# A change to a kernel

A Trainium2 kernel in raw Bass for eight cores. Each change is traced through the code before it is run; then its result is given, and at the end why.

## The inputs

From the reference program:

~~~python
D_MODEL = 1024
BATCH = 16
SEQ = 256
DEPTH = 2
DEC_BATCH = 8
DEC_SEQ = 2048
PAST_LEN = 256
GRID_W = 64
N_CONV_LAYERS = (DEPTH + 1) // 2
N_ATTN_LAYERS = DEPTH // 2
SC_WIDTH = D_MODEL // 2
SC_KERNEL = 3
CF_WIDTH = D_MODEL // 2
CF_KERNEL = 31
GQA_HEADS = 8
GQA_KV_HEADS = 2
GQA_HEAD_DIM = 64
MLA_HEADS = 8
MLA_Q_LORA = 384
MLA_KV_LORA = 256
MLA_NOPE = 64
MLA_ROPE = 32
MLA_V = 64
FFN_HIDDEN = ((8 * D_MODEL // 3 + 255) // 256) * 256
ROPE_THETA = 10000.0
NORM_EPS = 1e-6
Q_BLOCK = 128
N_MOD = 6
CONV_IN = 3 * SC_WIDTH + 2 * CF_WIDTH
CONV_MIX = SC_WIDTH + CF_WIDTH
GQA_Q = GQA_HEADS * GQA_HEAD_DIM
GQA_KV = GQA_KV_HEADS * GQA_HEAD_DIM
ATTN_IN = GQA_Q + 2 * GQA_KV + MLA_Q_LORA + MLA_KV_LORA + MLA_ROPE
ATTN_MIX = GQA_Q + MLA_HEADS * MLA_V
def setup_inputs(seed: int = 0) -> dict:
    key = jax.random.key(seed)
    ks = iter(jax.random.split(key, 40))
    f32 = jnp.float32
    def nrm(shape, scale=1.0):
        return jax.random.normal(next(ks), shape, f32) * scale
    def gain(shape):
        return 1.0 + nrm(shape, 0.05)
    na, nc = N_ATTN_LAYERS, N_CONV_LAYERS
    return {
        "x_prompt": nrm((BATCH, SEQ, D_MODEL)),
        "x_sample": nrm((DEC_BATCH, DEC_SEQ, D_MODEL)),
        "cache_gqa_k": nrm((DEC_BATCH, na, PAST_LEN, GQA_KV_HEADS, GQA_HEAD_DIM)),
        "cache_gqa_v": nrm((DEC_BATCH, na, PAST_LEN, GQA_KV_HEADS, GQA_HEAD_DIM)),
        "cache_mla_ckv": nrm((DEC_BATCH, na, PAST_LEN, MLA_KV_LORA)),
        "cache_mla_krope": nrm((DEC_BATCH, na, PAST_LEN, MLA_ROPE)),
        "c": nrm((DEC_BATCH, D_MODEL)),
        "c_ctx": nrm((D_MODEL,)),
        "ada_w": nrm((DEPTH, D_MODEL, N_MOD * D_MODEL), 0.5 * D_MODEL ** -0.5),
        "ada_b": nrm((DEPTH, N_MOD * D_MODEL), 0.02),
        "norm_pre": gain((DEPTH, 2, D_MODEL)),
        "norm_post": gain((DEPTH, 2, D_MODEL)),
        "conv_w_in": nrm((nc, D_MODEL, CONV_IN), D_MODEL ** -0.5),
        "conv_sc_w": nrm((nc, SC_KERNEL, SC_WIDTH), SC_KERNEL ** -0.5),
        "conv_cf_b_in": nrm((nc, 2 * CF_WIDTH), 0.02),
        "conv_cf_dw_w": nrm((nc, CF_KERNEL, CF_WIDTH), CF_KERNEL ** -0.5),
        "conv_cf_dw_b": nrm((nc, CF_WIDTH), 0.02),
        "conv_cf_ln_g": gain((nc, CF_WIDTH)),
        "conv_cf_ln_b": nrm((nc, CF_WIDTH), 0.02),
        "conv_w_out": nrm((nc, CONV_MIX, D_MODEL), CONV_MIX ** -0.5),
        "conv_b_out": nrm((nc, D_MODEL), 0.02),
        "attn_w_in": nrm((na, D_MODEL, ATTN_IN), D_MODEL ** -0.5),
        "attn_q_norm": gain((na, GQA_HEAD_DIM)),
        "attn_k_norm": gain((na, GQA_HEAD_DIM)),
        "attn_q_a_norm": gain((na, MLA_Q_LORA)),
        "attn_w_q_b": nrm((na, MLA_Q_LORA, MLA_HEADS * (MLA_NOPE + MLA_ROPE)), MLA_Q_LORA ** -0.5),
        "attn_kv_a_norm": gain((na, MLA_KV_LORA)),
        "attn_w_kv_b": nrm((na, MLA_KV_LORA, MLA_HEADS * (MLA_NOPE + MLA_V)), MLA_KV_LORA ** -0.5),
        "attn_w_out": nrm((na, ATTN_MIX, D_MODEL), ATTN_MIX ** -0.5),
        "ffn_w_gate": nrm((DEPTH, D_MODEL, FFN_HIDDEN), D_MODEL ** -0.5),
        "ffn_w_up": nrm((DEPTH, D_MODEL, FFN_HIDDEN), D_MODEL ** -0.5),
        "ffn_w_down": nrm((DEPTH, FFN_HIDDEN, D_MODEL), FFN_HIDDEN ** -0.5),
    }
~~~

## The kernel

This version passes the check below. Parts that the changes do not touch are left out, as marked.

~~~python
import numpy as np
import concourse.bass as bass
import concourse.mybir as mybir
from concourse.bass_utils import run_bass_kernel_spmd
F32 = mybir.dt.float32
BF16 = mybir.dt.bfloat16
AF = mybir.ActivationFunctionType
ALU = mybir.AluOpType
D = 1024
NS = 2048
NP_ = 512
NT = NS + NP_
FF = 2816
NHC = FF // 128
EPS = 1e-6
THETA = 10000.0
NK = 256 + NT
ARENA0 = 16512
ARENA1 = 229344
PADS31 = [15 + 512 * i for i in range(4)] + [2078, 2349]
PADS3 = [1 + 512 * i for i in range(4)] + [2050, 2307]
FFN_GROUPS = [[(0, 0, 512, 0), (512, 512, 512, 0), (2048, 1024, 256, 1)],
              [(1024, 0, 512, 0), (1536, 512, 512, 0), (2304, 1024, 256, 1)]]
ATT_BLOCKS = [(gt, gi, lt, n, v) for gi, g in enumerate(FFN_GROUPS) for (gt, lt, n, v) in g]
LAT_BLOCKS = [b for b in ATT_BLOCKS if b[4] == 0]
CTX_BLOCKS = [b for b in ATT_BLOCKS if b[4] == 1]
CONV_BLOCKS = LAT_BLOCKS + CTX_BLOCKS
SWAP16 = [(i + 16) % 32 for i in range(32)]
SWAP8 = [i + 8 if i % 16 < 8 else i - 8 for i in range(32)]
def _heads():
    for who in ("g", "m"):
        for p in range(4):
            for blk in LAT_BLOCKS[:2] + [None] + LAT_BLOCKS[2:]:
                for hh in range(2):
                    yield who, p, 2 * p + hh, blk
HEADS = list(_heads())
LAT_NO = {b[0]: i for i, b in enumerate(LAT_BLOCKS)}
UNITS = []
# ... lines 39 to 45 left out
LAST_UNIT = {_u[0]: _n for _n, _u in enumerate(UNITS)}
FIRST_UNIT = {_u[0]: _n for _n, _u in reversed(list(enumerate(UNITS)))}
PREP = {}
# ... lines 49 to 52 left out
COLS = {}
NCOL = 0
# ... lines 55 to 59 left out
def _rope_consts():
# ... lines 61 to 64 left out
    for half in (32, 16):
        C = np.zeros((128, NS), np.float64)
        S = np.zeros((128, NS), np.float64)
# ... lines 68 to 77 left out
class Sig:
    def __init__(self, nc, name, marks):
        self.h = nc.alloc_semaphore(name)
        self.name = name
        self.n = 0
        self.known = marks.get(name)
        self.mine = {}
    def inc(self, key, by=1):
        self.n += by
        self.mine[key] = self.n
        return self.h, by
    def at(self, key):
        return self.h, (0 if self.known is None else self.known[key])
class Banks:
    def __init__(self, ids, book, of):
        self.ids = ids
        self.i = 0
        self.book = book
        self.of = of
        self.free = []
    def take(self, key, sig, sig_key, width=1):
        at = self.i % len(self.ids)
        b = self.ids[at]
        self.i += width
        self.free = []
        for k in range(b, b + width):
            if k in self.book and self.book[k] not in self.free:
                self.free.append(self.book[k])
            self.book[k] = (sig, sig_key)
        self.of[key] = b
        return b
class Riders:
    def __init__(self):
        self.queue = ([], [])
        self.live = []
        self.since = [0, 0]
        self.need = [0, 0]
        self.done = [0, 0]
    def push(self, gen, gap, lane=0):
        self.queue[lane].append((gen, gap))
    def tick(self, times=1):
        for _ in range(times):
            for lane in range(2):
                if self.queue[lane] and self.since[lane] >= self.need[lane]:
                    gen, self.need[lane] = self.queue[lane].pop(0)
                    self.live.append((gen, lane))
                    self.since[lane] = 0
                self.since[lane] += 1
            for gen, lane in list(self.live):
                if next(gen, "end") == "end":
                    self.live.remove((gen, lane))
                    self.done[lane] += 1
    def drain(self, upto=None):
        while (self.queue[0] or self.queue[1] or self.live) if upto is None else self.done[0] < upto:
            self.tick()
def idle(ticks):
    for _ in range(ticks):
        yield
def build_pass(marks):
    nc = bass.Bass("TRN2", target_bir_lowering=False)
    def din(name, shape):
        return nc.dram_tensor(name, list(shape), F32, kind="ExternalInput").ap()
    def dout(name, shape):
        return nc.dram_tensor(name, list(shape), F32, kind="ExternalOutput").ap()
# ... lines 142 to 167 left out
    nk_d = dout("nk", [128, NP_])
    nv_d = dout("nv", [128, 4, 128])
    nckv_d = dout("nckv", [128, 2, NP_])
    nkr_d = dout("nkr", [32, NP_])
    x_scr = nc.dram_tensor("x_scr", [3, 128, 8 * NT], F32).ap()
    def x_block(t, gt, n):
        return t[:, 8 * gt:8 * (gt + n)].rearrange("p (c n) -> p c n", c=8)
# ... lines 175 to 177 left out
    def sb(name, shape, dt, at=None):
        n_sb[0] += 1
        n = (int(np.prod(shape[1:])) * size[dt] + 63) // 64 * 64
        o = off[0] if at is None else at
        if at is None:
            off[0] += n
        assert o + n <= ARENA1, (name, o + n)
        return nc.alloc_sbuf_tensor_at("%s_%d" % (name, n_sb[0]), list(shape), dt, offset=o)
# ... lines 186 to 202 left out
    tmpf = [sb("tmpf%d" % i, [128, 512], F32) for i in range(4)]
# ... lines 204 to 207 left out
    krf = sb("krf", [128, 512], F32, at=S0 + 4096)
    P0 = off[0]
    iot = sb("iot", [128, 128], F32, at=P0)
    HB = [sb("HB%d" % i, [128, 8, 1280], BF16, at=P0 + i * 20480) for i in range(2)]
# ... lines 212 to 231 left out
    QM = HB
    o += 2 * 20480
    QG = [sb("QG%d" % i, [128, 4, 1280], BF16, at=o + i * 10240) for i in range(2)]
    rk = [sb("rk%d" % j, [128, 512], F32, at=o + j * 2048) for j in range(4)]
    vout = sb("vout", [128, 4, 128], F32, at=o + 8192)
    kout = sb("kout", [128, NP_], F32, at=o + 10240)
    ckvo = sb("ckvo", [128, 2, NP_], F32, at=o + 12288)
    o += 2 * 10240
    KG = sb("KG", [128, 4, NK], BF16, at=o)
    oKG = [sb("oKG%d" % i, [128, 4, 1280], BF16, at=o + i * 10240) for i in range(2)]; o += 4 * NK * 2
    VG = sb("VG", [128, 22, 192], BF16, at=o)
    wout1 = sb("wout1", [128, 8, D], BF16, at=o - 4 * NK * 2 + 20480); o += 22 * 192 * 2
    ckvT = sb("ckvT", [128, 2, NK], BF16, at=o); o += 2 * NK * 2
    KM = [sb("KM%d" % i, [96, NK], BF16, at=o + i * NK * 2) for i in range(4)]
# ... lines 246 to 256 left out
    nsw = [sb("nsw%d" % i, [128, 512], F32, at=NSW0 + i * 2048) for i in range(2)]
    o = X0
    VM = [sb("VM%d" % i, [128, 22, 192], BF16, at=o + i * 8448) for i in range(2)]; o += 2 * 8448
# ... lines 260 to 265 left out
    def cat1(kc, grp, lt, n):
        return QG[grp][:, kc, lt:lt + n] if kc < 4 else QM[grp][:, 2 * (kc - 4), lt:lt + n]
    def o1(c, grp, lt, n):
        return QM[grp][:, 2 * c + 1, lt:lt + n] if c < 4 else oKG[grp][:, c - 4, lt:lt + n]
    psum = nc.alloc_psum_tensor("psum", [128, 8, 512], F32)
    ps = [psum[:, i, :] for i in range(8)]
    book, of = {}, {}
    bk = Banks(range(6), book, of)
# ... lines 274 to 280 left out
    def cv(name, i=0):
        return colv[:, COLS[name] + i:COLS[name] + i + 1]
    def A_(l, s, c, v):
        return Acoef[:, l, s, c, v:v + 1]
    def B_(l, s, c, v):
        return mod[:, l, 3 * s * 8 + c, v:v + 1]
    def G_(l, s, c, v):
        return Gcoef[:, l, s, c, v:v + 1]
    sigs = []
    def sig(name):
        s = Sig(nc, name, marks)
        sigs.append(s)
        return s
# ... lines 294 to 341 left out
    km = sig("k_projected")
    ks = sig("k_stats_summed")
    ka = sig("k_act")
    kd = sig("k_dve")
# ... lines 346 to 348 left out
    o_st = sig("cache_out_stored")
# ... lines 350 to 355 left out
    qac = sig("q_act")
    qd = sig("q_dve")
# ... lines 358 to 370 left out
    for sub_layer, after in (((0, 0), (0, 1)), ((0, 1), (1, 0)), ((1, 0), (1, 1)), ((1, 1), None)):
# ... lines 372 to 374 left out
    GAP = {}
# ... lines 376 to 385 left out
    N_BEFORE = (6 + 6, 6 + 6 + 6 + 6)
    n_in = len(CONV_BLOCKS)
    def ada_slot(ng):
        return ng if ng < 8 else ng % 4
    def gap(no):
        return GAP[jobs[no][0]]
    def down_steps(l, gi):
        g = FFN_GROUPS[gi]
        if (l, gi) == (1, 1):
            return [(nch, [g[0], g[2]]) for nch in range(8)] + [(nch, [g[1]]) for nch in range(8)]
        return [(nch, g) for nch in range(8)]
    def norm_bank(no):
        if jobs[no][1] == (1, 1) and jobs[no][3][1]:
            return ba
        return bn1 if jobs[no][1] == (0, 0) and jobs[no][3][1] else bn
    def h_key(l, s, gt):
        return {(0, 0): "in", (0, 1): (0, 0), (1, 0): (0, 1), (1, 1): (1, 0)}[l, s], gt
    def out_pair(sub_layer, c, grp, lt, n):
        if sub_layer == (1, 0):
            if c < 4:
                return HB[grp][:, 2 * c + 1:2 * c + 4:2, lt:lt + n]
            return oKG[grp][:, c - 4:c - 2, lt:lt + n]
        return HB[grp][:, c:c + 2, lt:lt + n]
    def out_chunk(sub_layer, c, grp, lt, n):
        return o1(c, grp, lt, n) if sub_layer == (1, 0) else HB[grp][:, c, lt:lt + n]
# ... lines 411 to 415 left out
            def sums(part):
                bank = norm_bank(no)
                b = bank.take((key, part), nrs, (key, part, "ln"))
                for u in bank.free:
                    pe.wait_ge(*u[0].at(u[1]))
                for c in range(0, 8, 2):
                    pe.wait_ge(*nsq[part].at((key, c)))
                    buf = (nsqA, nsqB)[part][sq_i[part] % 4]
                    sq_i[part] += 1
                    for i in range(2):
                        m = pe.matmul(ps[b][:, :n], ones_b[:], buf[:, i, :n], start=(c + i == 0), stop=(c + i == 7))
                    m.then_inc(*nsm.inc((key, part, c)))
# ... lines 428 to 538 left out
        for bi, (gt, grp, lt, n, v) in enumerate(CONV_BLOCKS):
# ... lines 540 to 589 left out
        for bi in range(last + 1):
# ... lines 591 to 630 left out
        for bi, (gt, grp, lt, n, v) in enumerate(ATT_BLOCKS):
# ... lines 632 to 682 left out
        def latent_queries(bi):
            (gt, grp, lt, n, v) = ATT_BLOCKS[bi]
            pe.wait_ge(*qd.at(("qa", gt, 2)))
            if bi == 0:
                pe.wait_ge(*qb_ld.at("all"))
            for p in range(4):
                b = bq.take(("qn", gt, p), *((qac, ("qn", gt, p)) if p < 2 else (qd, ("qn", gt, p))))
                for u in bq.free:
                    pe.wait_ge(*u[0].at(u[1]))
                for kc in range(3):
                    i = pe.matmul(ps[b][:, :n], wqb[:, kc, p * 128:(p + 1) * 128], qab[bi % 2][:, kc, :n],
                                  start=(kc == 0), stop=(kc == 2))
                i.then_inc(*q2.inc(("qn", gt, p)))
            for c in range(2):
                b = bq.take(("qr", gt, c), qac, ("qr", gt, c))
                for u in bq.free:
                    pe.wait_ge(*u[0].at(u[1]))
                for kc in range(3):
                    i = pe.matmul(ps[b][:, :n], wqb[:, kc, 512 + c * 128:512 + (c + 1) * 128], qab[bi % 2][:, kc, :n],
                                  start=(kc == 0), stop=(kc == 2))
                i.then_inc(*q2.inc(("qr", gt, c)))
        pe.wait_ge(*qw_ld.at("all"))
        pe.wait_ge(*nrs.at((h_key(1, 0, 2304), 1, "ln")))
        for bi, (gt, grp, lt, n, v) in enumerate(ATT_BLOCKS):
            h = QM[grp]
            def project(key, w, c):
                for kc in range(8):
                    i = pe.matmul(ps[b][:, :n], w[:, kc, c * 128:(c + 1) * 128], h[:, kc, lt:lt + n], start=(kc == 0), stop=(kc == 7))
                i.then_inc(*qm.inc(key))
            def head_sums(c0):
                b = bq.take(("qst", gt, c0), qac, ("ln", gt, c0), 2)
                for u in bq.free:
                    pe.wait_ge(*u[0].at(u[1]))
                for c in (c0, c0 + 1):
                    pe.wait_ge(*qac.at(("sq", gt, c)))
                    pe.matmul(ps[b + c - c0][:, :n], blk64_b[:], sqb[0][:, c, :n], start=True, stop=True).then_inc(*qs.inc((gt, c)))
# ... lines 719 to 808 left out
    def early_norms(side, norm, last_norm):
        for no in range(len(jobs) - 3, len(jobs) - 1):
            side.push(norm(no), gap(no))
        side.push(last_norm(), 0, 1)
    def first_job(l, gi):
        return N_BEFORE[l] + 3 * gi
    def act_prog(act):
# ... lines 816 to 818 left out
        def squares(no, part, c, src):
            key, n = jobs[no][0], jobs[no][3][3]
            h = hist[part]
            if len(h) >= 4:
                act.wait_ge(*nsm.at(h[-4]))
            act.activation((nsqA, nsqB)[part][len(h) % 4][:, :, :n], src, AF.Square).then_inc(*nsq[part].inc((key, c)))
            h.append((key, part, c))
        def norm(no):
            key, sub_layer, after, (gt, grp, lt, n, v) = jobs[no]
            def rstd(part):
                act.wait_ge(*nsm.at((key, part, 6)))
                if no and jobs[no - 1][1 + part] is not None:
                    act.wait_ge(*(nx, nt)[part].at((jobs[no - 1][0], 7)))
                r = nrsb[part][:, :n]
                act.activation(r, ps[bn.of[(key, part)]][:, :n], AF.Ln, bias=epsc[:, 0:1], scale=1.0 / D).then_inc(*nrs.inc((key, part, "ln")))
                act.wait_ge(*nrs.at((key, part, "ln")))
                act.activation(r, r, AF.Exp, scale=-0.5).then_inc(*nrs.inc((key, part, "exp")))
# ... lines 836 to 934 left out
        for bi, (gt, grp, lt, n, v) in enumerate(CONV_BLOCKS):
# ... lines 936 to 981 left out
        for bi in range(len(CONV_BLOCKS)):
# ... lines 983 to 1005 left out
        for bi, (gt, grp, lt, n, v) in enumerate(ATT_BLOCKS):
# ... lines 1007 to 1041 left out
        def latent_queries(bi):
            (gt, grp, lt, n, v) = ATT_BLOCKS[bi]
            for p in range(2):
                act.wait_ge(*q2.at(("qn", gt, p)))
                for hh in range(2):
                    act.activation(QM[grp][0:64, 2 * p + hh, lt:lt + n], ps[bq.of[("qn", gt, p)]][64 * hh:64 * hh + 64, :n], AF.Copy
                                   ).then_inc(*qac.inc(("qn", gt, p)))
            for c in range(2):
                if bi:
                    act.wait_ge(*qd.at(("rp", ATT_BLOCKS[bi - 1][0], c)))
                    act.wait_ge(*qp.at(("r", ATT_BLOCKS[bi - 1][0], c)))
                act.wait_ge(*q2.at(("qr", gt, c)))
                act.activation(rpf[c][:, :n], ps[bq.of[("qr", gt, c)]][:, :n], AF.Copy).then_inc(*qac.inc(("qr", gt, c)))
        for bi, (gt, grp, lt, n, v) in enumerate(ATT_BLOCKS):
            before = ATT_BLOCKS[bi - 1][0]
            if bi == 0:
                act.wait_ge(*okr_st.at(2304))
                act.wait_ge(*kd.at(("rdone", 2304)))
                act.wait_ge(*kd.at(("cn", 2304, 1)))
                act.wait_ge(*km.at(("v", 2304)))
                act.wait_ge(*x_st[job_no[h_key(1, 0, 2304)] % 2].at(h_key(1, 0, 2304)))
                act.wait_ge(*nt.at((h_key(1, 0, 2304), 7)))
            for c in range(4):
                act.wait_ge(*qm.at(("q", gt, c)))
                if bi:
                    act.wait_ge(*qs.at((before, c)))
                    act.wait_ge(*qd.at(("QG", before, c)))
                    act.wait_ge(*qp.at(("q", before, c)))
                p = ps[bq.of[("q", gt, c)]][:, :n]
                act.activation(sqb[0][:, c, :n], p, AF.Square).then_inc(*qac.inc(("sq", gt, c)))
                act.activation(ntmp[c][:, :n], p, AF.Copy, scale=cv("qn")).then_inc(*qac.inc(("qf", gt, c)))
            def head_rstd(c0):
                act.wait_ge(*qs.at((gt, c0 + 1)))
                b = bq.of[("qst", gt, c0)]
                act.activation(qrs[:, c0:c0 + 2, :n], psum[:, b:b + 2, :n], AF.Ln, bias=epsc[:, 0:1], scale=1.0 / 64
                               ).then_inc(*qac.inc(("ln", gt, c0)))
                act.wait_ge(*qac.at(("ln", gt, c0)))
                act.activation(qrs[:, c0:c0 + 2, :n], qrs[:, c0:c0 + 2, :n], AF.Exp, scale=-0.5).then_inc(*qac.inc(("rs", gt, c0)))
            for c in range(3):
                act.wait_ge(*qm.at(("qa", gt, c)))
# ... lines 1082 to 1084 left out
                p = ps[bq.of[("qa", gt, c)]][:, :n]
                act.activation(sqb[1][:, c, :n], p, AF.Square).then_inc(*qac.inc(("sqa", gt, c)))
                act.activation(qaf[:, c, :n], p, AF.Copy).then_inc(*qac.inc(("qaf", gt, c)))
                if c == 0:
                    head_rstd(0)
# ... lines 1090 to 1093 left out
            act.activation(rsb[0][:, :n], ps[bq.of[("qast", gt)]][:, :n], AF.Ln, bias=epsc[:, 0:1], scale=1.0 / 384
                           ).then_inc(*qac.inc(("lna", gt)))
            act.wait_ge(*qac.at(("lna", gt)))
            act.activation(rsb[0][:, :n], rsb[0][:, :n], AF.Exp, scale=-0.5).then_inc(*qac.inc(("rsa", gt)))
        latent_queries(len(ATT_BLOCKS) - 1)
        act.wait_ge(*qd.at("all"))
        act.wait_ge(*o_st.at("all"))
        for u, (j, kc, (gt, grp, lt, n, v), first, last) in enumerate(UNITS):
            if u >= 4:
# ... lines 1103 to 1112 left out
    def dve_prog(dve):
# ... lines 1114 to 1116 left out
        def post(no, part):
# ... lines 1118 to 1121 left out
            for c in range(8):
# ... lines 1123 to 1126 left out
                dve.scalar_tensor_tensor(t, out_chunk((l, s), c, grp, lt, n), G_(l, s, c, v), nrsb[part][:, :n],
                                         ALU.mult, ALU.mult).then_inc(*ntp.inc((key, c)))
                dve.wait_ge(*ntp.at((key, c)))
                dve.tensor_tensor(x[:, c, :n], x[:, c, :n], t, ALU.add).then_inc(*nx.inc((key, c)))
                if c % 2:
                    yield
        def last_norm():
            yield from idle(20)
            yield from post(len(jobs) - 1, 1)
        def norm(no):
# ... lines 1137 to 1149 left out
            for c in range(8):
# ... lines 1151 to 1154 left out
                dve.scalar_tensor_tensor(t, x[:, c, :n], A_(l, s, c, v), nrsb[1][:, :n],
                                         ALU.mult, ALU.mult).then_inc(*nt.inc((key, c)))
                if c % 2:
                    yield
# ... lines 1159 to 1227 left out
        dve.wait_ge(*iota_ok.at(0))
        dve.tensor_scalar(ident_b[:], iot[:], 0.0, None, ALU.is_equal).then_inc(*const_ok.inc("all"))
        for ci in range(4):
            dve.memset(zpad[ci][:], 0.0).then_inc(*pad0.inc("z"))
        dve.wait_ge(*c_ld.at("all"))
        dve.wait_ge(*const_ok.at("all"))
        def taps(ci):
            for j in range(31):
                dve.tensor_scalar((dg, dgo)[ci % 2][:, j, :], ident_b[:], cv("dww", j * 4 + ci), None, ALU.mult
                                  ).then_inc(*dgs.inc(("dw", ci)))
# ... lines 1238 to 1240 left out
        dve.wait_ge(*pad0.at("z"))
        dve.wait_ge(*const_ok.at("all"))
        for no in range(n_in):
            side.push(norm(no), gap(no))
        last = len(CONV_BLOCKS) - 1
        for bi, (gt, grp, lt, n, v) in enumerate(CONV_BLOCKS):
            side.drain(bi + 1)
            for ci in range(4):
                side.tick()
                dve.wait_ge(*cact.at(("s", ci, bi)))
                dve.scalar_tensor_tensor(zpad[ci][:, PADS31[bi]:PADS31[bi] + n], ps[bk.of[("a", ci, bi)]][:, :n], cv("cfbin", ci),
                                         tmpf[ci][:, :n], ALU.add, ALU.mult).then_inc(*zg.inc((ci, bi)))
                side.tick()
            if bi == 0:
# ... lines 1255 to 1259 left out
        for ci in range(4):
# ... lines 1261 to 1266 left out
            elif ci == 2:
                for j in range(12):
                    dve.tensor_scalar(dg[:, j, :], ident_b[:], cv("scw", j % 3 * 4 + j // 3), None, ALU.mult).then_inc(*dgs.inc(("sc", j // 3)))
        side.drain()
        dve.wait_ge(*dwm.at((3, last)))
        dve.memset(ppad[:], 0.0).then_inc(*pad0.inc("p"))
        dve.wait_ge(*pad0.at("p"))
        def layer_norm(bi):
            (gt, grp, lt, n, v) = CONV_BLOCKS[bi]
            yield from idle(3)
            dve.wait_ge(*lna.at(("m", bi)))
            dve.tensor_tensor(nrsb[1][:, :n], rsb[0][:, :n], rsb[0][:, :n], ALU.mult).then_inc(*lnv.inc(("mm", bi)))
            yield
            dve.wait_ge(*lnv.at(("mm", bi)))
# ... lines 1281 to 1292 left out
            for ci in range(4):
                dve.wait_ge(*lnv.at(("sub", bi, ci)))
                dve.tensor_tensor(ntmp[ci][:, :n], ntmp[ci][:, :n], rsb[1][:, :n], ALU.mult).then_inc(*lnv.inc(("mul", bi, ci)))
            yield
            yield
        for bi in range(last + 1):
            side.push(layer_norm(bi), 4)
        for ci in range(4):
            if ci:
                dve.wait_ge(*scm.at((ci - 1, last)))
            for k in range(last + 3):
                if k <= last:
                    n = CONV_BLOCKS[k][3]
                    dve.wait_ge(*cin.at(("xa", ci, k)))
                    dve.wait_ge(*cact.at(("gc", ci, k)))
                    dve.tensor_tensor(ppad[:, PADS3[k]:PADS3[k] + n], ps[bk.of[("xa", ci, k)]][:, :n], tmpf[k % 2][:, :n],
                                      ALU.mult).then_inc(*pw.inc((ci, k)))
                if k >= 2:
                    bi = k - 2
                    (gt, grp, lt, n, v) = CONV_BLOCKS[bi]
                    dve.wait_ge(*scm.at((ci, bi)))
                    dve.wait_ge(*cact.at(("gb", ci, bi)))
                    dve.tensor_tensor(cat0[:, ci, gt:gt + n], ps[bk.of[("sc", ci, bi)]][:, :n], tmpf[2 + bi % 2][:, :n],
                                      ALU.mult).then_inc(*yaw.inc((ci, bi)))
                side.tick()
        side.drain()
        dve.wait_ge(*cin.at(("gb", 3, last)))
        wout(0, "cbout")
        ffn(0)
        for bi, (gt, grp, lt, n, v) in enumerate(ATT_BLOCKS):
            if bi == 3:
                side.drain()
            k0 = 256 + gt
            c0 = gt - NS
            side.tick(10)
            dve.wait_ge(*ka.at(("kf", gt)))
            if v == 0:
                dve.stream_shuffle(tmpf[1][:, :n], tmpf[0][:, :n], SWAP16).then_inc(*kd.inc(("ksh", gt)))
                dve.wait_ge(*rk_ld.at(gt))
                dve.wait_ge(*kd.at(("ksh", gt)))
                dve.tensor_tensor(tmpf[1][:, :n], tmpf[1][:, :n], rk[1][:, :n], ALU.mult).then_inc(*kd.inc(("kb", gt)))
                dve.wait_ge(*kp.at(("k", gt)))
                dve.wait_ge(*kd.at(("kb", gt)))
                dve.tensor_tensor(tmpf[1][:, :n], tmpf[1][:, :n], tmpf[2][:, :n], ALU.add).then_inc(*kd.inc(("kc", gt)))
                dve.wait_ge(*ka.at(("krf", gt)))
                dve.stream_shuffle(tmpf[3][64:96, :n], krf[64:96, :n], SWAP8).then_inc(*kd.inc(("rsh", gt)))
                dve.wait_ge(*kd.at(("rsh", gt)))
                dve.tensor_tensor(tmpf[3][64:96, :n], tmpf[3][64:96, :n], rk[3][64:96, :n], ALU.mult).then_inc(*kd.inc(("rb", gt)))
                dve.wait_ge(*kp.at(("r", gt)))
                dve.wait_ge(*kd.at(("rb", gt)))
                dve.tensor_tensor(KM[0][64:96, k0:k0 + n], tmpf[3][64:96, :n], krf[64:96, :n], ALU.add).then_inc(*kd.inc(("rdone", gt)))
                dve.wait_ge(*ka.at(("krs", gt)))
                dve.wait_ge(*kd.at(("kc", gt)))
                for g in range(2):
                    r0 = 64 * g
                    dve.tensor_tensor(KG[r0:r0 + 64, 3 * g, k0:k0 + n], tmpf[1][r0:r0 + 64, :n], rsb[0][r0:r0 + 64, :n], ALU.mult
                                      ).then_inc(*kd.inc(("kdone", gt)))
            else:
                dve.wait_ge(*ka.at(("krf", gt)))
                dve.tensor_copy(KM[0][64:96, k0:k0 + n], krf[64:96, c0:c0 + n]).then_inc(*kd.inc(("rdone", gt)))
                dve.wait_ge(*ka.at(("krs", gt)))
                dve.tensor_tensor(kout[:, c0:c0 + n], tmpf[0][:, :n], rsb[0][:, :n], ALU.mult).then_inc(*kd.inc(("ko", gt)))
                dve.wait_ge(*kd.at(("ko", gt)))
                for g in range(2):
                    r0 = 64 * g
                    dve.tensor_copy(KG[r0:r0 + 64, 3 * g, k0:k0 + n], kout[r0:r0 + 64, c0:c0 + n]).then_inc(*kd.inc(("kdone", gt)))
            dve.wait_ge(*ka.at(("crs", gt)))
            for cc in range(2):
                p = ps[bk.of[("c", gt, cc)]][:, :n]
                if v == 0:
                    dve.scalar_tensor_tensor(ckvT[:, cc, k0:k0 + n], p, cv("kvan", cc), rsb[1][:, :n], ALU.mult, ALU.mult
                                             ).then_inc(*kd.inc(("cn", gt, cc)))
                else:
                    dve.scalar_tensor_tensor(ckvo[:, cc, c0:c0 + n], p, cv("kvan", cc), rsb[1][:, :n], ALU.mult, ALU.mult
                                             ).then_inc(*kd.inc(("cn", gt, cc)))
                    dve.wait_ge(*kd.at(("cn", gt, cc)))
                    dve.tensor_copy(ckvT[:, cc, k0:k0 + n], ckvo[:, cc, c0:c0 + n]).then_inc(*kd.inc(("co", gt, cc)))
            dve.wait_ge(*km.at(("v", gt)))
            nv = n // 128
            pv = ps[bk.of[("v", gt)]][:, 0:n].rearrange("p (t g d) -> p t g d", t=nv, g=2)
            if v:
                dve.tensor_copy(vout[:, c0 // 128:c0 // 128 + nv, :].rearrange("p t (g d) -> p t g d", g=2), pv).then_inc(*kd.inc(("vo", gt)))
            for g in range(2):
                dve.tensor_copy(VG[:, k0 // 128:k0 // 128 + nv, 128 * g:128 * g + 64], pv[:, :, g, :]).then_inc(*kd.inc(("v", gt)))
            side.tick(4)
        def latent_queries(bi):
            (gt, grp, lt, n, v) = ATT_BLOCKS[bi]
            for p in range(2, 4):
                dve.wait_ge(*q2.at(("qn", gt, p)))
                for hh in range(2):
                    dve.tensor_copy(QM[grp][0:64, 2 * p + hh, lt:lt + n], ps[bq.of[("qn", gt, p)]][64 * hh:64 * hh + 64, :n]
                                    ).then_inc(*qd.inc(("qn", gt, p)))
            for c in range(2):
                dve.wait_ge(*qac.at(("qr", gt, c)))
                if bi:
                    dve.wait_ge(*qrow.at(ATT_BLOCKS[bi - 1][0]))
                if v == 0:
                    dve.stream_shuffle(nrsb[c][:, :n], rpf[c][:, :n], SWAP8).then_inc(*qd.inc(("rsh", gt, c)))
                    dve.wait_ge(*qd.at(("rsh", gt, c)))
                    dve.tensor_tensor(nrsb[c][:, :n], nrsb[c][:, :n], rq[LAT_NO[gt] % 2][3][:, :n], ALU.mult).then_inc(*qd.inc(("rb", gt, c)))
                    dve.wait_ge(*qp.at(("r", gt, c)))
                    dve.wait_ge(*qd.at(("rb", gt, c)))
                    dve.tensor_tensor(rpb[:, c, :n], rpf[c][:, :n], nrsb[c][:, :n], ALU.add).then_inc(*qd.inc(("rp", gt, c)))
                else:
                    dve.tensor_copy(rpb[:, c, :n], rpf[c][:, :n]).then_inc(*qd.inc(("rp", gt, c)))
        for bi, (gt, grp, lt, n, v) in enumerate(ATT_BLOCKS):
            for c in range(4):
                dve.wait_ge(*qac.at(("qf", gt, c)))
                if v == 0:
                    t = nsw[c % 2]
                    dve.stream_shuffle(t[:, :n], ntmp[c][:, :n], SWAP16).then_inc(*qd.inc(("sh", gt, c)))
                    dve.wait_ge(*rq_ld[LAT_NO[gt] % 2].at(gt))
                    dve.wait_ge(*qd.at(("sh", gt, c)))
                    dve.tensor_tensor(t[:, :n], t[:, :n], rq[LAT_NO[gt] % 2][1][:, :n], ALU.mult).then_inc(*qd.inc(("b", gt, c)))
                    dve.wait_ge(*qp.at(("q", gt, c)))
                    dve.wait_ge(*qd.at(("b", gt, c)))
                    dve.tensor_tensor(t[:, :n], ntmp[c][:, :n], t[:, :n], ALU.add).then_inc(*qd.inc(("c", gt, c)))
                    dve.wait_ge(*qac.at(("rs", gt, c // 2 * 2)))
                    dve.wait_ge(*qd.at(("c", gt, c)))
                    dve.tensor_tensor(QG[grp][:, c, lt:lt + n], t[:, :n], qrs[:, c, :n], ALU.mult).then_inc(*qd.inc(("QG", gt, c)))
                else:
                    dve.wait_ge(*qac.at(("rs", gt, c // 2 * 2)))
                    dve.tensor_tensor(QG[grp][:, c, lt:lt + n], ntmp[c][:, :n], qrs[:, c, :n], ALU.mult).then_inc(*qd.inc(("QG", gt, c)))
            if bi:
                latent_queries(bi - 1)
            dve.wait_ge(*qac.at(("rsa", gt)))
            for c in range(3):
                if bi >= 2:
                    dve.wait_ge(*q2.at(("qr", ATT_BLOCKS[bi - 2][0], 1)))
                dve.scalar_tensor_tensor(qab[bi % 2][:, c, :n], qaf[:, c, :n], cv("qan", c), rsb[0][:, :n], ALU.mult, ALU.mult
                                         ).then_inc(*qd.inc(("qa", gt, c)))
        latent_queries(len(ATT_BLOCKS) - 1)
        dve.wait_ge(*qd.at(("rp", 2304, 1)))
        dve.tensor_copy(epsc[:], epsc[:]).then_inc(*qd.inc("all"))
        def invert(j):
            who, p, h, blk = HEADS[j]
            lrow = 0 if (h // 4 if who == "g" else h % 2) else 64
            dve.wait_ge(*pvm.at(LAST_UNIT[j]))
            if j >= 2:
                dve.wait_ge(*ctw.at(j - 2))
            o = 64 * (h % 2)
            dve.reciprocal(ntmp[j % 2][o:o + 64, :], ps[bv.of[("O", j)]][lrow:lrow + 64, :]).then_inc(*rcp.inc(j))
        def write(j):
            who, p, h, blk = HEADS[j]
            orow = 64 if (h // 4 if who == "g" else h % 2) else 0
            o = 64 * (h % 2)
            dve.wait_ge(*rcp.at(j))
            if who == "g" and h % 2 == 0:
                dve.wait_ge(*sm.at(LAST_UNIT[j + 1]))
            for (gt, grp, lt, n, v), c0 in ([(blk, 0)] if blk is not None else [(CTX_BLOCKS[0], 0), (CTX_BLOCKS[1], 256)]):
                dve.tensor_tensor(cat1(p + (4 if who == "m" else 0), grp, lt, n)[o:o + 64, :], ps[bv.of[("O", j)]][orow:orow + 64, c0:c0 + n],
                                  ntmp[j % 2][o:o + 64, c0:c0 + n], ALU.mult).then_inc(*ctw.inc(j))
        def latent_kv(p, step):
            if step == 0 and p >= 2:
# ... lines 1447 to 1449 left out
            if step < 6:
                c0, cn = step * 512, min(512, NK - step * 512)
                for hh in range(2):
                    dve.tensor_copy(KM[p % 2 * 2 + hh][0:64, c0:c0 + cn], b[64 * hh:64 * hh + 64, :cn]).then_inc(*prd.inc((p, step)))
            else:
                t0 = 4 * (step - 6)
# ... lines 1456 to 1474 left out
    def pool_prog(pool):
        last_q = []
        def rope_rows(pool, bi):
            (gt, grp, lt, n, v) = ATT_BLOCKS[bi]
            for c in range(2):
                if v == 0:
                    pool.wait_ge(*qac.at(("qr", gt, c)))
                    pool.wait_ge(*qd.at(("rsh", gt, c)))
                    pool.wait_ge(*qp.at(last_q[-1]))
                    pool.tensor_tensor(rpf[c][:, :n], rpf[c][:, :n], rq[LAT_NO[gt] % 2][2][:, :n], ALU.mult).then_inc(*qp.inc(("r", gt, c)))
                    last_q.append(("r", gt, c))
                else:
                    qp.mine[("r", gt, c)] = qp.n
# ... lines 1488 to 1490 left out
        def ada0(ng):
            if ng >= 8:
                pool.wait_ge(*ada_mm.at((0, ng - 4 if ng >= 12 else ng - 8)))
            pool.dma_start(out=awb0[ada_slot(ng)][:], in_=ada_w_d[0, ng]).then_inc(*aw_ld[ada_slot(ng)].inc(ng, 16))
# ... lines 1495 to 1550 left out
        pool.dma_start(out=wkr[:], in_=wkr_d).then_inc(*kw_ld.inc("r", 16))
        pool.dma_start(out=wv[:], in_=wv_d).then_inc(*kw_ld.inc("all", 16))
        pool.wait_ge(*dnm.at((0, 7, 2304)))
        pool.dma_start(out=wckv[:], in_=wckv_d).then_inc(*cw_ld.inc("all", 16))
        pool.memset(KG[64:128, 0, :], 0.0).then_inc(*vm1.inc("z0"))
        pool.memset(KG[64:128, 2, :], 0.0).then_inc(*vm1.inc("z2"))
        pool.memset(KG[0:64, 1, :], 0.0).then_inc(*vm1.inc("z1"))
        pool.memset(KG[0:64, 3, :], 0.0).then_inc(*vm1.inc("z3"))
        pool.wait_ge(*vm1.at("z3"))
        pool.memset(VG[:, :, 64:128], 1.0).then_inc(*vm1.inc("VG"))
        for g in range(2):
            for par in range(2):
                r0 = 64 * par
                pool.dma_start(out=KG[r0:r0 + 64, 2 * g + par, 0:256], in_=ckT_d[r0:r0 + 64, g, :]).then_inc(*cst_ld.inc("k", 16))
            pool.dma_start(out=VG[:, 0:2, 128 * g:128 * g + 64], in_=cv_d[:, :, g, :]).then_inc(*cst_ld.inc("v", 16))
        pool.dma_start(out=ckvT[:, :, 0:256], in_=cckvT_d).then_inc(*cst_ld.inc("c", 16))
        pool.dma_start(out=KM[0][64:96, 0:256], in_=ckrT_d).then_inc(*cst_ld.inc("all", 16))
        pool.dma_start(out=wq[:], in_=wq_d).then_inc(*qw_ld.inc("q", 16))
        pool.dma_start(out=wqa[:], in_=wqa_d).then_inc(*qw_ld.inc("all", 16))
        for bi, (gt, grp, lt, n, v) in enumerate(ATT_BLOCKS):
            k0 = 256 + gt
            if v == 0:
                pool.wait_ge(*vm1.at("VG"))
                if bi:
                    pool.wait_ge(*kp.at(("r", LAT_BLOCKS[LAT_NO[gt] - 1][0])))
                pool.wait_ge(*rk_ld.at(gt))
                pool.wait_ge(*ka.at(("kf", gt)))
                pool.tensor_tensor(tmpf[2][:, :n], tmpf[0][:, :n], rk[0][:, :n], ALU.mult).then_inc(*kp.inc(("k", gt)))
                pool.wait_ge(*ka.at(("krf", gt)))
                pool.wait_ge(*kd.at(("rsh", gt)))
                pool.wait_ge(*kp.at(("k", gt)))
                pool.tensor_tensor(krf[64:96, :n], krf[64:96, :n], rk[2][64:96, :n], ALU.mult).then_inc(*kp.inc(("r", gt)))
            pool.wait_ge(*kd.at(("kdone", gt)))
            pool.dma_start(out=KG[64:128, 1, k0:k0 + n], in_=KG[0:64, 0, k0:k0 + n]).then_inc(*kdup.inc((gt, 0), 16))
            pool.dma_start(out=KG[0:64, 2, k0:k0 + n], in_=KG[64:128, 3, k0:k0 + n]).then_inc(*kdup.inc("all", 16))
        pool.wait_ge(*km.at(("v", 2304)))
        pool.wait_ge(*nt.at((h_key(1, 0, 2304), 7)))
        pool.dma_start(out=wqb[:], in_=wqb_d).then_inc(*qb_ld.inc("b", 16))
        pool.dma_start(out=wkvb[:], in_=wkvb_d).then_inc(*qb_ld.inc("all", 16))
        for bi, (gt, grp, lt, n, v) in enumerate(ATT_BLOCKS):
            if v == 0:
                pool.wait_ge(*rq_ld[LAT_NO[gt] % 2].at(gt))
                for c in range(4):
                    pool.wait_ge(*qac.at(("qf", gt, c)))
                    pool.wait_ge(*qd.at(("sh", gt, c)))
                    pool.wait_ge(*(qp.at(last_q[-1]) if last_q else kp.at(("r", 1536))))
                    pool.tensor_tensor(ntmp[c][:, :n], ntmp[c][:, :n], rq[LAT_NO[gt] % 2][0][:, :n], ALU.mult).then_inc(*qp.inc(("q", gt, c)))
                    last_q.append(("q", gt, c))
            else:
# ... lines 1600 to 1606 left out
        for i in range(1, 4):
            pool.dma_start(out=KM[i][64:96, :], in_=KM[0][64:96, :]).then_inc(*krow.inc("rope", 16))
        pool.wait_ge(*qd.at("all"))
        pool.wait_ge(*q2.at(("qr", 2304, 1)))
        pool.wait_ge(*qp.at(last_q[-1]))
# ... lines 1612 to 1619 left out
    def sp_prog(sp):
        sp.dma_start(out=colv[:], in_=cols_d).then_inc(*c_ld.inc("all", 16))
        def load(no):
            key, sub_layer, after, (gt, grp, lt, n, v) = jobs[no]
# ... lines 1624 to 1634 left out
        def store(no):
            key, sub_layer, after, (gt, grp, lt, n, v) = jobs[no]
            dst = y_d if after is None else x_scr[2 * sub_layer[0] + sub_layer[1]]
            if no == len(jobs) - 1:
                for c in (0, 4):
                    sp.wait_ge(*nx.at((key, c + 3)))
                    sp.dma_start(out=x_block(dst, gt, n)[:, c:c + 4, :], in_=xblk[no % 2][:, c:c + 4, :n]
                                 ).then_inc(*x_st[no % 2].inc(key, 16))
                return
            sp.wait_ge(*nx.at((key, 7)))
            sp.dma_start(out=x_block(dst, gt, n), in_=xblk[no % 2][:, :, :n]).then_inc(*x_st[no % 2].inc(key, 16))
        def rope_k(gt):
            if gt == 0:
                sp.wait_ge(*dnm.at((0, 7, 2304)))
            else:
                before = LAT_BLOCKS[LAT_NO[gt] - 1][0]
                sp.wait_ge(*kd.at(("rdone", before)))
                sp.wait_ge(*kp.at(("r", before)))
                sp.wait_ge(*rk_ld.at(before))
            for j, src in enumerate((C64_d, S64_d, C32_d, S32_d)):
                sp.dma_start(out=rk[j][:], in_=src[:, gt:gt + 512]).then_inc(*rk_ld.inc(gt, 16))
        def rope_q(gt):
            i = LAT_NO[gt]
            if i >= 2:
                before = LAT_BLOCKS[i - 2][0]
                sp.wait_ge(*qd.at(("rp", before, 1)))
                sp.wait_ge(*rq_ld[i % 2].at(before))
            for j, src in enumerate((C64_d, S64_d, C32_d, S32_d)):
                sp.dma_start(out=rq[i % 2][j][:], in_=src[:, gt:gt + 512]).then_inc(*rq_ld[i % 2].inc(gt, 16))
        def rope_out(gt, n):
            c0 = gt - NS
            sp.wait_ge(*ka.at(("krf", gt)))
            sp.dma_start(out=nkr_d[:, c0:c0 + n], in_=krf[64:96, c0:c0 + n]).then_inc(*okr_st.inc(gt, 16))
        last_pp = n_in + 12
        for no in range(last_pp - 1):
            if no >= 2 and jobs[no - 2][1] is not None:
                store(no - 2)
            load(no)
        rope_k(0)
        rope_k(512)
        store(last_pp - 3)
        load(last_pp - 1)
        store(last_pp - 2)
        rope_k(1024)
        store(last_pp - 1)
        rope_out(2048, 256)
        rope_k(1536)
        rope_out(2304, 256)
        for gt, cn in ((2048, 0), (2304, 256)):
            sp.wait_ge(*kd.at(("v", gt)))
        sp.dma_start(out=nk_d, in_=kout[:]).then_inc(*o_st.inc("k", 16))
        sp.dma_start(out=nckv_d, in_=ckvo[:]).then_inc(*o_st.inc("c", 16))
        sp.dma_start(out=nv_d, in_=vout[:]).then_inc(*o_st.inc("all", 16))
        for no in (last_pp - 2, last_pp - 1):
            sp.wait_ge(*nt.at((jobs[no][0], 7)))
            sp.wait_ge(*x_st[no % 2].at(jobs[no][0]))
        for i in range(2):
            rope_q(LAT_BLOCKS[i][0])
        for bi, (gt, grp, lt, n, v) in enumerate(ATT_BLOCKS):
            sp.wait_ge(*qd.at(("rp", gt, 1)))
            sp.wait_ge(*qm.at(("qa", gt, 2)))
            for h in range(8):
                sp.dma_start(out=QM[grp][64:96, h, lt:lt + n], in_=rpb[32 * (h % 4):32 * (h % 4) + 32, h // 4, :n]
                             ).then_inc(*qrow.inc(gt, 16))
            if v == 0 and LAT_NO[gt] + 2 < 4:
                rope_q(LAT_BLOCKS[LAT_NO[gt] + 2][0])
        sp.wait_ge(*pvm.at(len(UNITS) - 1))
        for no in range(last_pp, len(jobs) + 2):
            if no >= last_pp + 2:
                store(no - 2)
            if no < len(jobs):
                load(no)
        for i in range(2):
            sp.wait_ge(x_st[i].h, max(x_st[i].n, 1))
    with nc.Block() as block:
        block.tensor(pe_prog)
        block.scalar(act_prog)
        block.vector(dve_prog)
        block.gpsimd(pool_prog)
        block.sync(sp_prog)
    return nc, {s.name: s.mine for s in sigs}
def build_nc():
    _, marks = build_pass({})
    nc, again = build_pass(marks)
    assert marks == again
    return nc
_NC_CACHE = {}
def kernel(x_prompt, x_sample, cache_gqa_k, cache_gqa_v, cache_mla_ckv, cache_mla_krope, c, c_ctx,
# ... lines 1723 to 1733 left out
    def kmajor(w):
        w = f(w)
        return g(w.reshape(w.shape[0] // 128, 128, w.shape[1]).transpose(1, 0, 2))
# ... lines 1737 to 1785 left out
    R = res.results
# ... lines 1787 to 1791 left out
    nv = [np.asarray(R[i]["nv"]).transpose(1, 0, 2).reshape(NP_, 128) for i in range(8)]
# ... lines 1793 to 1800 left out
~~~

## The check

Each version is built for the chip and then run in the instruction-level simulator with its race detector on. The run must end, and the outputs must be finite and agree with the reference within bounds. A version can fail by a data race, a semaphore race, a deadlock, NaN or inf, wrong values, a read of memory that it has not written, or a refusal by the build. The simulator fills memory that was never written with NaN and refuses most reads of bytes that still belong to an earlier tile.

## Change 1, to the kernel above

~~~diff
--- before.py
+++ after.py
@@ -1325,19 +1325,27 @@
             k0 = 256 + gt
             c0 = gt - NS
             side.tick(10)
-            dve.wait_ge(*ka.at(("kf", gt)))
             if v == 0:
+                dve.wait_ge(*ka.at(("krf", gt)))
+                dve.stream_shuffle(tmpf[3][64:96, :n], krf[64:96, :n], SWAP8).then_inc(*kd.inc(("rsh", gt)))
+                dve.wait_ge(*ka.at(("kf", gt)))
                 dve.stream_shuffle(tmpf[1][:, :n], tmpf[0][:, :n], SWAP16).then_inc(*kd.inc(("ksh", gt)))
                 dve.wait_ge(*rk_ld.at(gt))
+                dve.wait_ge(*kd.at(("rsh", gt)))
+                dve.tensor_tensor(tmpf[3][64:96, :n], tmpf[3][64:96, :n], rk[3][64:96, :n], ALU.mult).then_inc(*kd.inc(("rb", gt)))
                 dve.wait_ge(*kd.at(("ksh", gt)))
                 dve.tensor_tensor(tmpf[1][:, :n], tmpf[1][:, :n], rk[1][:, :n], ALU.mult).then_inc(*kd.inc(("kb", gt)))
+            dve.wait_ge(*km.at(("v", gt)))
+            nv = n // 128
+            pv = ps[bk.of[("v", gt)]][:, 0:n].rearrange("p (t g d) -> p t g d", t=nv, g=2)
+            if v:
+                dve.tensor_copy(vout[:, c0 // 128:c0 // 128 + nv, :].rearrange("p t (g d) -> p t g d", g=2), pv).then_inc(*kd.inc(("vo", gt)))
+            for g in range(2):
+                dve.tensor_copy(VG[:, k0 // 128:k0 // 128 + nv, 128 * g:128 * g + 64], pv[:, :, g, :]).then_inc(*kd.inc(("v", gt)))
+            if v == 0:
                 dve.wait_ge(*kp.at(("k", gt)))
                 dve.wait_ge(*kd.at(("kb", gt)))
                 dve.tensor_tensor(tmpf[1][:, :n], tmpf[1][:, :n], tmpf[2][:, :n], ALU.add).then_inc(*kd.inc(("kc", gt)))
-                dve.wait_ge(*ka.at(("krf", gt)))
-                dve.stream_shuffle(tmpf[3][64:96, :n], krf[64:96, :n], SWAP8).then_inc(*kd.inc(("rsh", gt)))
-                dve.wait_ge(*kd.at(("rsh", gt)))
-                dve.tensor_tensor(tmpf[3][64:96, :n], tmpf[3][64:96, :n], rk[3][64:96, :n], ALU.mult).then_inc(*kd.inc(("rb", gt)))
                 dve.wait_ge(*kp.at(("r", gt)))
                 dve.wait_ge(*kd.at(("rb", gt)))
                 dve.tensor_tensor(KM[0][64:96, k0:k0 + n], tmpf[3][64:96, :n], krf[64:96, :n], ALU.add).then_inc(*kd.inc(("rdone", gt)))
@@ -1367,13 +1375,6 @@
                                              ).then_inc(*kd.inc(("cn", gt, cc)))
                     dve.wait_ge(*kd.at(("cn", gt, cc)))
                     dve.tensor_copy(ckvT[:, cc, k0:k0 + n], ckvo[:, cc, c0:c0 + n]).then_inc(*kd.inc(("co", gt, cc)))
-            dve.wait_ge(*km.at(("v", gt)))
-            nv = n // 128
-            pv = ps[bk.of[("v", gt)]][:, 0:n].rearrange("p (t g d) -> p t g d", t=nv, g=2)
-            if v:
-                dve.tensor_copy(vout[:, c0 // 128:c0 // 128 + nv, :].rearrange("p t (g d) -> p t g d", g=2), pv).then_inc(*kd.inc(("vo", gt)))
-            for g in range(2):
-                dve.tensor_copy(VG[:, k0 // 128:k0 // 128 + nv, 128 * g:128 * g + 64], pv[:, :, g, :]).then_inc(*kd.inc(("v", gt)))
             side.tick(4)
         def latent_queries(bi):
             (gt, grp, lt, n, v) = ATT_BLOCKS[bi]
@@ -1396,21 +1397,29 @@
                 else:
                     dve.tensor_copy(rpb[:, c, :n], rpf[c][:, :n]).then_inc(*qd.inc(("rp", gt, c)))
         for bi, (gt, grp, lt, n, v) in enumerate(ATT_BLOCKS):
-            for c in range(4):
-                dve.wait_ge(*qac.at(("qf", gt, c)))
-                if v == 0:
-                    t = nsw[c % 2]
+            for k in range(5):
+                if k < 4 and v == 0:
+                    c, t = k, nsw[k % 2]
+                    dve.wait_ge(*qac.at(("qf", gt, c)))
+                    if c >= 2:
+                        dve.wait_ge(*qd.at(("QG", gt, c - 2)))
                     dve.stream_shuffle(t[:, :n], ntmp[c][:, :n], SWAP16).then_inc(*qd.inc(("sh", gt, c)))
                     dve.wait_ge(*rq_ld[LAT_NO[gt] % 2].at(gt))
                     dve.wait_ge(*qd.at(("sh", gt, c)))
                     dve.tensor_tensor(t[:, :n], t[:, :n], rq[LAT_NO[gt] % 2][1][:, :n], ALU.mult).then_inc(*qd.inc(("b", gt, c)))
+                if k and v == 0:
+                    c, t = k - 1, nsw[(k - 1) % 2]
+                    if bi == 0 and c == 3:
+                        dve.wait_ge(*o_st.at("all"))
                     dve.wait_ge(*qp.at(("q", gt, c)))
                     dve.wait_ge(*qd.at(("b", gt, c)))
                     dve.tensor_tensor(t[:, :n], ntmp[c][:, :n], t[:, :n], ALU.add).then_inc(*qd.inc(("c", gt, c)))
                     dve.wait_ge(*qac.at(("rs", gt, c // 2 * 2)))
                     dve.wait_ge(*qd.at(("c", gt, c)))
                     dve.tensor_tensor(QG[grp][:, c, lt:lt + n], t[:, :n], qrs[:, c, :n], ALU.mult).then_inc(*qd.inc(("QG", gt, c)))
-                else:
+                if k and v:
+                    c = k - 1
+                    dve.wait_ge(*qac.at(("qf", gt, c)))
                     dve.wait_ge(*qac.at(("rs", gt, c // 2 * 2)))
                     dve.tensor_tensor(QG[grp][:, c, lt:lt + n], ntmp[c][:, :n], qrs[:, c, :n], ALU.mult).then_inc(*qd.inc(("QG", gt, c)))
             if bi:
@@ -1678,18 +1687,18 @@
         rope_k(1024)
         store(last_pp - 1)
         rope_out(2048, 256)
-        rope_k(1536)
-        rope_out(2304, 256)
-        for gt, cn in ((2048, 0), (2304, 256)):
-            sp.wait_ge(*kd.at(("v", gt)))
-        sp.dma_start(out=nk_d, in_=kout[:]).then_inc(*o_st.inc("k", 16))
-        sp.dma_start(out=nckv_d, in_=ckvo[:]).then_inc(*o_st.inc("c", 16))
-        sp.dma_start(out=nv_d, in_=vout[:]).then_inc(*o_st.inc("all", 16))
         for no in (last_pp - 2, last_pp - 1):
             sp.wait_ge(*nt.at((jobs[no][0], 7)))
             sp.wait_ge(*x_st[no % 2].at(jobs[no][0]))
         for i in range(2):
             rope_q(LAT_BLOCKS[i][0])
+        rope_k(1536)
+        rope_out(2304, 256)
+        for gt, cn in ((2048, 0), (2304, 256)):
+            sp.wait_ge(*kd.at(("co", gt, 1)))
+        sp.dma_start(out=nk_d, in_=kout[:]).then_inc(*o_st.inc("k", 16))
+        sp.dma_start(out=nckv_d, in_=ckvo[:]).then_inc(*o_st.inc("c", 16))
+        sp.dma_start(out=nv_d, in_=vout[:]).then_inc(*o_st.inc("all", 16))
         for bi, (gt, grp, lt, n, v) in enumerate(ATT_BLOCKS):
             sp.wait_ge(*qd.at(("rp", gt, 1)))
             sp.wait_ge(*qm.at(("qa", gt, 2)))
~~~

### Trace

1. The hunks in order.
 - K loop, DVE, top: the shared `ka ("kf", gt)` wait becomes a wait for latent blocks only. The krf shuffle and its multiply (`rsh`, `rb`; tmpf[3], krf, rk[3]) move to the front. The V copies (`vo`, `v`; vout, VG, PSUM bank of `("v", gt)`) move before `kc`.
 - K loop, DVE, end: the old V block goes, with its `km ("v", gt)` wait.
 - Q loop, DVE: four trips become five, with shuffle and `b` of chunk k placed ahead of `c` and `QG` of chunk k-1. Two waits are new: `qd ("QG", gt, c - 2)` and, at block 0 chunk 3, `o_st "all"`.
 - SP: the nt/x_st waits and two rope_q calls move ahead of `rope_k(1536)`. The stores of nk, nckv and nv now wait for `kd ("co", gt, 1)`.

2. Does the early krf shuffle read ready bytes? `ka.at(("krf", gt))` precedes it. rk[3] is read after `rk_ld.at(gt)` and after `kd ("rsh")`, so the same-engine read-after-write keeps the wait that the Trainium skill's Vector engine page demands. Pool overwrites krf only after `qd`'s counterpart here, `kd.at(("rsh", gt))`. The last add still waits for `kp ("r")` and `kd ("rb")`. tmpf[1] still goes ksh, wait, kb, wait, kc. Each increment travels with its instruction.

3. What does the removed `kf` wait cost a context block? At gt = 2048, n = 256, `kout` is written from tmpf[0] and rsb[0] after `ka.at(("krs", gt))`. ka counts up in the order of one strict-FIFO engine. The ACT lines for this loop are left out, so kf before krs is not printed. krs is the reciprocal root made from the sums of squares of k, and the Q loop of the same design copies the chunk right after squaring it. No printed line shows krs before kf.

4. Can waiting for `km ("v", gt)` earlier close a cycle? DVE now holds kc, rdone, kdone and cn until PE has made V. PE would have to need one of these for V of the same block. The only printed route is a bank: `bk` has six, and `take` waits for its earlier user. The K loop of PE is left out. In the order k, r, c0, c1, two sums, V, the seventh take would meet the bank of k, which ACT frees. With fewer takes it would meet the block before, whose DVE work is all issued earlier. A cycle needs c to be taken six ahead of V, which nothing printed shows. The rider ticks do not separate: `side.tick(10)` stays before both places and `side.tick(4)` after both.

5. Are the earlier VG writes ordered with Pool's work? Block 0 formerly reached VG after `kp ("k", 0)`, which follows `vm1 "VG"`. Now it writes VG[:, 2:6, 0:64] and [:, 2:6, 128:192] with no wait for `vm1 "VG"` before it; its last wait is `km ("v", 0)`. Pool's memset covers columns 64:128, and the cache DMAs cover chunks 0:2 of the other columns. No byte is shared. The old tenant of these addresses is from the FFN phase; V's matmuls come after the FFN's on PE, and the Trainium skill says that matmuls complete in program order, so `km` carries that order for PE's reads. KG writes still follow `kp ("k")`, hence the memsets.

6. Who relied on `kd ("v", gt)` as the last mark of a block? SP did: kout, ckvo and vout were stored after it. The new mark `("co", gt, 1)` comes after vo, v, ko and both cn in a context block, so the three stores read finished bytes. Printed ACT waits at the Q start name `("rdone", 2304)` and `("cn", 2304, 1)` directly. Bank releases are keyed and recounted by the two-pass marks. The ACT and PE waits inside the K loop are left out; this stays a small open risk.

7. Q loop, trips by hand, latent gt = 0.
 - k = 0: sh0 and b0 in nsw[0].
 - k = 1: sh1 and b1 in nsw[1]; then c0 and QG0 from nsw[0].
 - k = 2: wait for QG0, sh2 into nsw[0], b2; then c1 and QG1 from nsw[1].
 - k = 3: wait for QG1, sh3 into nsw[1]; then c2 and QG2.
 - k = 4: c3 and QG3.

 Does nsw get overwritten too early? The new wait closes it inside a block. For the next block, sh0 writes nsw[0], last read by QG2, and the wait for `("c", gt, 3)` already passed QG2's count. sh1 writes nsw[1] after the wait for the new sh0, which exceeds QG3's count.

8. Does Pool or ACT stall on the new order? Pool takes chunks 0 to 3, each after `qf` and `sh`; sh3 is issued before c2, so nothing is held back. DVE at k = 1 waits for qf1, and ACT makes qf0 to qf3 before `head_rstd(0)` without needing QG of this block. A context block uses trips k = 1 to 4 for c = 0 to 3, with the `qf` wait kept. No cycle.

9. What now protects the three stores from QG writes? The old order put rope_q behind them on SP. Bytes: a QG[0] chunk is 1280 · 2 = 2560, so chunk 3 spans 7680 to 10240 from the base. vout spans 8192 to 10240, and kout and ckvo lie from 10240 on, inside QG[1]. Chunk 2 ends at 7680, so chunk 3 is the first to meet vout. The wait `if bi == 0 and c == 3` stands before c3 and its QG write, and `o_st "all"` is 48, the full count of three DMAs. QG[1] is first written at block 3, later on the same DVE queue. Closed.

10. Can that wait hang? SP issues the stores after `ka ("krf", 2304)` and `kd ("co", 2304, 1)`, both K-phase work that DVE has already issued. It can be met.

11. Can SP's moved waits hang? `nt` of job last_pp-1 is done by DVE at the latest in `side.drain()` at bi == 3, before that block. Block 3 (gt = 1024) uses rope_k(1024), issued earlier. rope_k(1536) is needed only at bi = 4, and `rope_out(2048)` and `store(last_pp - 1)` still precede. No cycle.

12. Does the early rope_q overwrite live bytes? It now runs during K blocks 3 to 5. The declaration of rq is left out. The waits that travel with it, nt and x_st of the last two x blocks, fit a home in memory that those blocks used; rq_ld serves no other purpose in the K phase. `rope_q` of later blocks keeps its `rp` and rq_ld waits. An overlap with a K-phase buffer cannot be shown.

13. Weighing. No printed line gives a failure. The riskiest new access is QG chunk 3 over vout while the store reads it, closed by `dve.wait_ge(*o_st.at("all"))`; the WAR on nsw is closed by the `c - 2` wait. What remains is unseen: rq's address and K-loop waits that might lean on `("v", gt)`, either of which would show as a race. The forecast is a pass.

Verdict before the run: it passes the check (chance of passing: 80 in 100).

### Result

The version passed the check. It also gave the right result on a Trainium2 chip.

## Why change 1 passed

A near version failed with a data race:

~~~text
RaceCondition: Single-core race (core 0)
WRITE(QG0_78_120) without proper synchronization with prior op READ(vout_84_126) that updates cache_out_stored to 48, but this WRITE only waited on cache_out_stored >= 0. The prior op is SDMA packets on HWDGE queue of SP (qSPDynamicHW) engines 0,1,2,3,4,5,6,7,8,9,10,11,12,13,14,15 (#59 on engine 0).
Prior Instruction I-26325 :  SP DMACopy out=[dt.float32@nv_set:[[512, 128], [1, 512]]] in=[dt.float32@vout_84_126_set:[[512, 128], [1, 512]]] queue=qSPDynamicHW mode=Copy oob_is_err=True cce_op=AluOpType.bypass single_packet=False ant_dge_precooked=True  update:S[cache_out_stored]+=16
[cut]
~~~

From that version to this one:

~~~diff
--- before.py
+++ after.py
@@ -1410,4 +1410,6 @@
                 if k and v == 0:
                     c, t = k - 1, nsw[(k - 1) % 2]
+                    if bi == 0 and c == 3:
+                        dve.wait_ge(*o_st.at("all"))
                     dve.wait_ge(*qp.at(("q", gt, c)))
                     dve.wait_ge(*qd.at(("b", gt, c)))
~~~

The place most easily broken is the Q loop's write into `QG[0]` chunk 3 at block 0. From the shared base, the chunk spans bytes 7680 to 10240. `vout` sits at `o + 8192` and spans 8192 to 10240, so the write for `lt` = 0, `n` = 512 (7680 to 8704) meets bytes that SP's `nv_d` store reads.

Before the change SP issued `rope_q` behind the three stores on its own queue, and DVE waited on `rq_ld` before `("b", gt, c)`. The Trainium skill's DMA page says that when a later descriptor on one engine's queue completes, an earlier one has finished reading. Both transfers span 128 partitions, hence all 16 engines, so the full `rq_ld` count covered the store's read. The change issues `rope_q(LAT_BLOCKS[i][0])` first, and that cover is gone.

The near version lacked only `if bi == 0 and c == 3:` with `dve.wait_ge(*o_st.at("all"))`. Its message names exactly this pair: a `QG0` write against the `vout` read of I-26325, which brings `cache_out_stored` to 48 while the write waited on `>= 0`. The added wait asks for that 48. `kout` starts at 10240 and `ckvo` at 12288, both inside `QG[1]`, which is first written at block 3 behind the same wait. The deciding rule is in the code (addresses, waits) and the message.

The trace in hindsight. The forecast was right. Step 9 decided it: it found the overlap of chunk 3 with `vout`, the lost SP order and the full count of 48, and the near message confirms the clash of `QG0` with `vout`, the missing order and the 48; the chunk number and the lost SP order follow from the code. No conclusion proved false here. Step 10 has one slip: `("krf", 2304)` is a count of `ka`, ACT's signal, so DVE did not issue that work but had waited for it in its K loop; the wait can still be met. Step 9 left unsaid how the old order protected the bytes: through the `rq_ld` wait and queue order. Steps 3, 4 and 6 rested on left-out K-loop lines of ACT and PE, and step 12 on the unprinted address of `rq`, together with a guess at when the loads run. The pass settles these doubts for the simulated schedule. The chip run adds a right result there.

To carry over. When loads move ahead of stores on one DMA queue, check which later writers were ordered behind those stores only by waiting for the loads; each overlapping write then has to be ordered behind the store again, for example by a wait for the store's full count earlier on the writer's engine.
